# A change to a kernel

A Trainium2 kernel in raw Bass. Each change is traced through the code before it is run; then its result is given, and at the end why.

## The inputs

From the reference program:

~~~python
D_MODEL = 2048
BATCH = 1
SEQ = 128
DEPTH = 2
DEC_BATCH = 1
DEC_SEQ = 128
PAST_LEN = 128
GRID_W = 64
ROPE_THETA = 10000.0
Q_BLOCK = 128
EPS = 1e-6
HEAD_DIM = 128
N_EVEN = (DEPTH + 1) // 2
N_ODD = DEPTH // 2
DA_HEADS = 8
DA_SUB = HEAD_DIM // 2
GQ_HEADS = 8
GQ_KV_HEADS = 2
GQ_REP = GQ_HEADS // GQ_KV_HEADS
ML_HEADS = 8
ML_DK = 128
ML_DV = 128
ML_CHUNK = 64
ML_CONV = 3
MLA_HEADS = 8
MLA_Q_RANK = 512
MLA_KV_RANK = 256
MLA_NOPE = 128
MLA_ROPE = 64
MLA_V = 128
D_FF = 5632
FFN_CONV = 3
EVEN_WIDTHS = (DA_HEADS * HEAD_DIM, DA_HEADS * HEAD_DIM, DA_HEADS * HEAD_DIM,
               GQ_HEADS * HEAD_DIM, GQ_KV_HEADS * HEAD_DIM, GQ_KV_HEADS * HEAD_DIM)
ODD_WIDTHS = (ML_HEADS * ML_DK, ML_HEADS * ML_DK, ML_HEADS * ML_DV, ML_HEADS * ML_DV,
              4 * ML_HEADS, MLA_Q_RANK, MLA_KV_RANK, MLA_ROPE)
EVEN_IN = sum(EVEN_WIDTHS)
ODD_IN = sum(ODD_WIDTHS)
EVEN_MIX = DA_HEADS * HEAD_DIM + GQ_HEADS * HEAD_DIM
~~~

The reference program's inputs, by name, type and shape:

~~~text
x_prompt: float32 [1, 128, 2048]
x_sample: float32 [1, 128, 2048]
cache_da_k: float32 [1, 1, 8, 2, 128, 64]
cache_da_v: float32 [1, 1, 8, 128, 128]
cache_gq_k: float32 [1, 1, 2, 128, 128]
cache_gq_v: float32 [1, 1, 2, 128, 128]
cache_mla_ckv: float32 [1, 1, 128, 256]
cache_mla_kpe: float32 [1, 1, 128, 64]
state_ml_C: float32 [1, 1, 2, 8, 128, 128]
state_ml_n: float32 [1, 1, 2, 8, 128]
state_ml_m: float32 [1, 1, 2, 8]
c: float32 [1, 2048]
c_ctx: float32 [2048]
norm1_g: float32 [2, 2048]
norm2_g: float32 [2, 2048]
w_mod: float32 [2, 2048, 12288]
b_mod: float32 [2, 12288]
even_w_in: float32 [1, 2048, 4608]
even_w_out: float32 [1, 2048, 2048]
da_lambda: float32 [1, 4, 64]
da_subln_g: float32 [1, 128]
gq_q_norm_g: float32 [1, 128]
gq_k_norm_g: float32 [1, 128]
odd_w_in: float32 [1, 2048, 4960]
odd_w_out: float32 [1, 2048, 2048]
ml_conv_w: float32 [1, 3, 2048]
ml_conv_b: float32 [1, 2048]
ml_gate_b: float32 [1, 32]
ml_norm_g: float32 [1, 128]
mla_q_norm_g: float32 [1, 512]
mla_w_uq: float32 [1, 512, 1536]
mla_kv_norm_g: float32 [1, 256]
mla_w_ukv: float32 [1, 256, 2048]
ffn_w_up: float32 [2, 2048, 11264]
ffn_conv_w: float32 [2, 3, 11264]
ffn_conv_b: float32 [2, 11264]
ffn_w_down: float32 [2, 5632, 2048]
final_norm_g: float32 [2048]
~~~

## The kernel

This version passes the check below. Parts that the changes do not touch are left out, as marked.

~~~python
from contextlib import ExitStack
import concourse.bass as bass
import numpy as np
from concourse import mybir
F32 = mybir.dt.float32
F32R = mybir.dt.float32r
ALU = mybir.AluOpType
ACT = mybir.ActivationFunctionType
X_AXIS = mybir.AxisListType.X
P = 128
D = 2048
KD = D // P
T = 128
NT = 2 * T
DEPTH = 2
GRID_W = 64
EPS = 1e-6
HEADS = 8
KV_HEADS = 2
SUB = 64
Q_RANK, KV_RANK = 512, 256
NOPE = 128
D_FF = 5632
KF = D_FF // P
EVEN_TILES = 36
EVEN_ORDER = (8, 6, 7, 0, 2, 4, 1, 3, 5)
LAM_INIT = 0.8 - 0.6
MASKED = -1.0e30
RAW = 8
SPLIT = 4
CHUNKS = 2
SLABW = 512
# ... lines 33 to 38 stand in the diff
C_COS_SUB, C_SIN_SUB, C_COS_HD, C_SIN_HD = 512, 640, 768, 896
C_MASK = 1024
C_SEL = 1280
C_SUM = 1408
C_COLUMN = 1410
NCONST = 1441
QUAD = 32
QUADS = P // QUAD
def constants():
    c = np.zeros((P, NCONST), np.float32)
    c[:, C_IDENT:C_IDENT + P] = np.eye(P)
    c[:, C_ONES:C_ONES + P] = 1.0
    t = np.arange(T)
    for width, rot, cos, sin in ((SUB, C_ROT_SUB, C_COS_SUB, C_SIN_SUB), (P, C_ROT_HD, C_COS_HD, C_SIN_HD)):
        quarter = width // 4
        inv = np.float32(10000.0) ** (-np.arange(quarter, dtype=np.float32) / quarter)
        for f in range(P):
            g = f % width
            axis, half, j = g // (2 * quarter), (g // quarter) % 2, g % quarter
            pos = (t // GRID_W if axis == 0 else t % GRID_W).astype(np.float32)
            angle = pos * inv[j]
            c[f, cos:cos + T] = np.cos(angle)
            c[f, sin:sin + T] = np.sin(angle)
            if half == 0:
                c[f + quarter, rot + f] = -1.0
            else:
                c[f - quarter, rot + f] = 1.0
    c[:, C_MASK:C_MASK + T] = np.where(t[:, None] <= t[None, :], 0.0, MASKED)
    c[:, C_MASK + T:C_MASK + 2 * T] = np.where(t[:, None] >= t[None, :], 0.0, MASKED)
    for direction in range(2):
        for kind in range(2):
            for stream in range(2):
                for h in range(HEADS):
                    col = C_SEL + 16 * (4 * direction + 2 * kind + stream) + 8 * stream + h
                    c[16 * direction + 8 * kind + h, col] = 1.0
    c[:, C_COLUMN + 15] = 1.0
    return c
PARAMS = (
    ("b_mod", DEPTH * 6 * KD), ("norm1_g", DEPTH * KD), ("norm2_g", DEPTH * KD), ("final_norm_g", KD),
    ("ffn_conv_w", DEPTH * 3 * 2 * KF), ("ffn_conv_b", DEPTH * 2 * KF), ("ml_conv_w", 3 * 2 * HEADS),
    ("ml_conv_b", 2 * HEADS), ("c_ctx", KD), ("c", KD), ("da_subln_g", 1), ("gq_q_norm_g", 1),
    ("gq_k_norm_g", 1), ("ml_norm_g", 1), ("mla_q_norm_g", Q_RANK // P), ("mla_kv_norm_g", KV_RANK // P),
)
ODD_TAIL = ((4 * D // 2, 416), (4 * D // 2 + 416, 448))
PCOL = {}
_at = 0
for _name, _rows in PARAMS:
    PCOL[_name] = _at
    _at += _rows
NPAR = _at
def slabs_of(w, starts, width=SLABW):
    rows = w.reshape(-1, CHUNKS, P, w.shape[1]).transpose(0, 2, 1, 3)
    return np.ascontiguousarray(np.stack([rows[:, :, :, n:n + width] for n in starts]))
def laid_out(given):
    def features_first(a):
        return np.ascontiguousarray(np.moveaxis(a, -1, 0))
    out = {"constants": constants()}
    out["params"] = np.ascontiguousarray(np.concatenate([given[n].reshape(-1, P) for n, _ in PARAMS]).T)
    tokens = np.concatenate([given["x_prompt"][0], given["x_sample"][0]])
    out["x"] = np.ascontiguousarray(tokens.T.reshape(KD, P, NT).transpose(1, 0, 2))
    out["da_lambda"] = given["da_lambda"]
    da_k = given["cache_da_k"][0, 0].transpose(1, 3, 0, 2).reshape(P, HEADS, T)
    gq_k = features_first(given["cache_gq_k"][0, 0]).reshape(P, KV_HEADS, T)
    out["k_cache"] = np.ascontiguousarray(np.concatenate([da_k, gq_k], axis=1))
    values = np.concatenate([given["cache_da_v"][0, 0], given["cache_gq_v"][0, 0]])
    out["v_cache"] = np.ascontiguousarray(values.transpose(1, 0, 2))
    out["ckv_cache"] = np.ascontiguousarray(given["cache_mla_ckv"][0, 0].T.reshape(2, P, T).transpose(1, 0, 2))
    out["kpe_cache"] = np.ascontiguousarray(given["cache_mla_kpe"][0, 0].T)
    state = np.concatenate([given["state_ml_C"][0, 0], given["state_ml_n"][0, 0][..., None]], axis=-1)
    out["state"] = np.ascontiguousarray(state.reshape(2 * HEADS, P, P + 1).transpose(1, 0, 2))
    out["m0"] = np.concatenate([np.zeros((HEADS, 2), np.float32), given["state_ml_m"][0, 0].T])
    out["gate_b"] = given["ml_gate_b"].reshape(4 * HEADS, 1)
    out["w_mod"] = np.stack([slabs_of(w, range(0, 6 * D, SLABW)) for w in given["w_mod"]])
    out["even_w_in"] = slabs_of(given["even_w_in"][0], [SLABW * g for g in EVEN_ORDER])
    out["even_w_out"] = slabs_of(given["even_w_out"][0], range(0, D, SLABW))
    out["odd_w_in"] = slabs_of(given["odd_w_in"][0], range(0, 8 * SLABW, SLABW))
    for n, (n0, width) in enumerate(ODD_TAIL):
        out[f"odd_w_tail{n}"] = slabs_of(given["odd_w_in"][0], [n0], width)[0]
    out["odd_w_out"] = slabs_of(given["odd_w_out"][0], range(0, D, SLABW))
    ups = [n + half for n in range(0, D_FF, SLABW) for half in (0, D_FF)]
    for l in range(DEPTH):
        out[f"ffn_w_up{l}"] = slabs_of(given["ffn_w_up"][l], ups)
        out[f"ffn_w_down{l}"] = slabs_of(given["ffn_w_down"][l], range(0, D, SLABW))
    out["mla_w_uq"] = slabs_of(given["mla_w_uq"][0], range(0, 4 * 384, 384), 384)
    out["mla_w_ukv"] = slabs_of(given["mla_w_ukv"][0], range(0, D, SLABW))
    return out
class Tally:
    def __init__(self, sem):
        self.sem, self.base = sem, 0
    def at(self, n):
        return self.base + n
    def advance(self, n):
        self.base += n
def wait(eng, sem, value):
    if not isinstance(value, int) or value > 0:
        eng.wait_ge(sem, value)
class Phase:
    def __init__(self, load, iters, groups, per_group, mods=0, iter0=0, by_halves=True, one_bank=False, after_one_bank=False):
# ... lines 137 to 152 stand in the diff
        self.ends = [self.seq.index(("own", g, per_group - 1)) for g in range(groups)]
        self.mod_ends = [self.seq.index(("mod", j, MOD_SLABS - 1)) for j in range(mods)]
        self.by_halves = by_halves
        self.own0 = self.group0 = self.mod0 = self.half0 = 0
        self.slot0 = [0] * RAW
        self.before = [("own", 0)] * RAW
        self.next = None
    def own(self, i, o):
        return self.own0 + i * len(self.own_at) + o
    def mod_slab(self, i, m):
        return (self.mod0 + i * self.mods) * MOD_SLABS + m
    def used(self, i, s):
        if self.seq[s][0] == "own":
            return "own", self.own(i, self.own_at.index(s)) + 1
        return "mod", self.mod_slab(i, self.mod_at.index(s)) + 1
    def group(self, i, g):
        return self.group0 + i * self.groups + g
    def half(self, i, g):
        return self.half0 + i * self.groups + g
    def mod_group(self, i, j):
        return self.mod0 + i * self.mods + j
    def loads_of(self, slot):
        return (self.slabs - slot + RAW - 1) // RAW if self.slabs > slot else 0
    def mod_bank(self, j):
        return MOD_BANK if self.one_bank else MOD_BANK + j % 2
    def first_bank(self, g):
        return 2 * ((self.group0 + g) % 2)
def plan(phases):
    own = group = mod = half = 0
    held, last = [0] * RAW, [("own", 0)] * RAW
    for n, ph in enumerate(phases):
        ph.own0, ph.group0, ph.mod0, ph.half0 = own, group, mod, half
        ph.slot0, ph.before = list(held), list(last)
        assert ph.iters == 1 or ph.groups % 2 == 0
        for slot in range(RAW):
            k = ph.loads_of(slot)
            held[slot] += k * ph.iters
            if k:
                last[slot] = ph.used(ph.iters - 1, slot + RAW * (k - 1))
        own += ph.iters * len(ph.own_at)
        group += ph.iters * ph.groups
        mod += ph.iters * ph.mods
        half += ph.iters * ph.groups if ph.by_halves else 0
        ph.next = phases[n + 1] if n + 1 < len(phases) else None
    assert mod == DEPTH * MOD_GROUPS
def rolled(eng, iters, body):
    if iters == 1:
        body(0, True, True)
        return
    body(0, True, False)
    if iters > 2:
        with eng.Fori(1, iters - 1) as i:
            body(i, False, False)
    body(iters - 1, False, True)
def over(ap, n):
    return ap.unsqueeze(len(ap.shape)).broadcast_to([*ap.shape, n])
def trunk(nc, ins, outs):
    ctx = ExitStack()
    with ctx:
        def sb(name, shape, dt=F32, scope=ctx):
            return scope.enter_context(nc.sbuf_tensor(name, shape, dt))
        def tally(name):
            return Tally(ctx.enter_context(nc.semaphore(name)))
        raw = sb("raw", [P, RAW, CHUNKS, SLABW])
        w_hi = sb("w_hi", [P, SPLIT, CHUNKS, SLABW], F32R)
        w_lo = sb("w_lo", [P, SPLIT, CHUNKS, SLABW], F32R)
        x = sb("x", [P, KD, NT])
        const = sb("const", [P, NCONST])
        par = sb("par", [P, NPAR])
        mod = sb("mod", [P, DEPTH, 6 * KD, 2])
        norm_gain = sb("norm_gain", [P, DEPTH, 2, KD, 2])
        cond = sb("cond", [P, KD, QUAD])
        mod_rows = sb("mod_rows", [P, 2, SLABW])
        mod_sums = sb("mod_sums", [P, GROUP, 2])
        lam = sb("lam", [P, 1])
# ... lines 228 to 233 stand in the diff
        ident = const[:, C_IDENT:C_IDENT + P]
        ones = const[:, C_ONES:C_ONES + P]
        landed = [tally(f"landed{s}") for s in range(RAW)]
        hi_done = tally("hi_done")
        lo_done = tally("lo_done")
        slab_used = tally("slab_used")
        mod_used = tally("mod_used")
        half_ready = tally("half_ready")
        part_copied = tally("part_copied")
        summed = tally("summed")
        resid = tally("resid")
        squared = tally("squared")
        paired = tally("paired")
        folded = tally("folded")
        norm_summed = tally("norm_summed")
        norm_mean = tally("norm_mean")
        norm_root = tally("norm_root")
        norm_inv = tally("norm_inv")
        norm_spread = tally("norm_spread")
        normed = tally("normed")
        modulated = tally("modulated")
        xs_hi = tally("xs_hi")
        xs_lo = tally("xs_lo")
        rows_out = tally("rows_out")
        rows_turned = tally("rows_turned")
        mod_summed = tally("mod_summed")
        mod_done = tally("mod_done")
        tap = [tally(f"tap{n}") for n in range(3)]
        silu_done = tally("silu_done")
        act_done = tally("act_done")
        mov_hi = tally("mov_hi")
        mov_lo = tally("mov_lo")
        small_in = tally("small_in")
        tokens_in = tally("tokens_in")
        lam_in = tally("lam_in")
        state_in = tally("state_in")
        pool_step = tally("pool_step")
        stored = tally("stored")
        pe_step = tally("pe_step")
        act_step = tally("act_step")
        dve_step = tally("dve_step")
        def one(n):
            return n if isinstance(n, int) else bass.ds(n, 1)
        def slab_of(w, n, k):
            if isinstance(n, int):
                return w[n, k]
            return w[bass.ds(n, 1), k].rearrange("a p c n -> p (a c) n")
        def plain(w, first, groups_per_iter):
            def load(sp, slot, i, g, k):
                return sp.dma_start(raw[:, slot], slab_of(w, i * groups_per_iter + (g + first), k))
            return load
        def half_rows(w, first):
            def load(sp, slot, i, g, k):
                return sp.dma_start(raw[:, slot], slab_of(w, g, first + k))
            return load
        def odd_tail_load(sp, slot, i, g, k):
            return sp.dma_start(raw[:, slot, :, 0:ODD_TAIL[g][1]], ins[f"odd_w_tail{g}"][k])
        def uq_load(sp, slot, i, g, k):
            return sp.dma_start(raw[:, slot, :, 0:384], ins["mla_w_uq"][g, k])
        def ukv_load(sp, slot, i, g, k):
            return sp.dma_start(raw[:, slot], ins["mla_w_ukv"][2 * g + k, 0])
        KS = KD // CHUNKS
# ... lines 296 to 303 stand in the diff
            "odd_vo": Phase(plain(ins["odd_w_in"], 4, 4), 1, 4, KS, mods=2),
            "odd_tail": Phase(odd_tail_load, 1, 2, KS, by_halves=False),
            "uq": Phase(uq_load, 1, 4, Q_RANK // (P * CHUNKS), by_halves=False),
            "ukv": Phase(ukv_load, 1, 2, 2, by_halves=False),
            ("out", 1): Phase(plain(ins["odd_w_out"], 0, 2), 2, 2, KS),
            ("up", 1): Phase(plain(ins["ffn_w_up1"], 0, 2), 11, 2, KS),
        }
        for l in range(DEPTH):
            ph["down", l] = Phase(plain(ins[f"ffn_w_down{l}"], 0, 2), 2, 2, KF // CHUNKS)
        order = ["mod", "even_in", ("out_b", 0), ("out_a", 0), ("up", 0), ("up_end", 0), ("down", 0),
                 "odd_qk", "odd_vo", "odd_tail", "uq", "ukv", ("out", 1), ("up", 1), ("down", 1)]
        plan([ph[k] for k in order])
        def mod_columns(f, i, j):
            l = f.mod0 // MOD_GROUPS
            return l, GROUP * (f.mod_group(i, j) - l * MOD_GROUPS)
        def mod_load(sp, f, slot, i, j, k):
            l = f.mod0 // MOD_GROUPS
            return sp.dma_start(raw[:, slot], slab_of(ins["w_mod"][l], f.mod_group(i, j) - l * MOD_GROUPS, k))
        def load_slab(sp, f, i, s, in_slot_before):
            slot = s % RAW
            what, count = in_slot_before
            if what == "own":
                wait(sp, hi_done.sem, count)
                wait(sp, lo_done.sem, count)
            else:
                wait(sp, mod_used.sem, count)
            kind, g, k = f.seq[s]
            dma = f.load(sp, slot, i, g, k) if kind == "own" else mod_load(sp, f, slot, i, g, k)
            dma.then_inc(landed[slot].sem, 16)
        def sp_first(sp, f):
            if f is not None:
# ... lines 335 to 349 stand in the diff
            return landed[slot].sem, 16 * (f.slot0[slot] + i * f.loads_of(slot) + s // RAW + 1)
        def split_hi(act, f, i, o):
            q, s = f.own(i, o), f.own_at[o]
            act.wait_ge(*slab_landed(f, i, s))
            wait(act, slab_used.sem, q - SPLIT + 1)
            act.activation(w_hi[:, o % SPLIT], raw[:, s % RAW], ACT.Copy).then_inc(hi_done.sem, 1)
        def split_lo(dve, f, i, o):
            q, s = f.own(i, o), f.own_at[o]
            dve.wait_ge(hi_done.sem, q + 1)
            wait(dve, slab_used.sem, q - SPLIT + 1)
            dve.tensor_tensor(w_lo[:, o % SPLIT], raw[:, s % RAW], w_hi[:, o % SPLIT].bitcast(F32),
                              ALU.subtract).then_inc(lo_done.sem, 1)
        def split_stream(eng, f, split, places, also=None, left=(), beside=None):
            owns = len(f.own_at)
            def body(i, first, last):
                for s, (kind, g, k) in enumerate(f.seq):
                    run_pieces(f, places, i, s, first, left)
                    if kind == "mod":
                        continue
                    if beside and first:
                        beside(eng, f.own_at.index(s))
                    ahead = f.own_at.index(s) + SPLIT
                    if ahead < owns:
                        due = f, i, ahead
                    elif not last:
                        due = f, i + 1, ahead - owns
                    else:
                        due = f.next, 0, ahead - owns
                    if due[0] is not None:
                        split(eng, *due)
                        if also:
                            also(eng, *due)
            rolled(eng, f.iters, body)
            return left_over(f, places)
        def placed(f, pieces, mod_pieces):
            return [(end + d, piece, g)
                    for ends, all_ in ((f.ends, pieces), (f.mod_ends, mod_pieces))
                    for g, end in enumerate(ends) for d, piece in enumerate(all_) if piece is not None]
        def run_pieces(f, places, i, s, first, left=()):
            if first:
                for at, call in left:
                    if at == s or (s == f.slabs - 1 and at > s):
                        call()
            for at, piece, g in places:
                if at == s:
                    piece(i, g)
                elif at == s + f.slabs and not first:
                    piece(i - 1, g)
        def left_over(f, places):
            return [(s - f.slabs, lambda piece=piece, g=g: piece(f.iters - 1, g))
                    for s in range(f.slabs, 2 * f.slabs) for at, piece, g in places if at == s]
        def product_stream(pe, f, slab_products, left, beside=None, mod_steps=()):
            also = [lambda i, j, one=one: one(pe, f, i, j) for one in mod_steps] or [None]
            places = placed(f, [], [None, *also, None, lambda i, j: turn_mod(pe, f, i, j)])
            def body(i, first, last):
                for s, (kind, g, k) in enumerate(f.seq):
                    if kind == "mod":
                        pe.wait_ge(*slab_landed(f, i, s))
                        mod_products(pe, f, i, s, g, k).then_inc(mod_used.sem, 1)
                    else:
                        o = f.own_at.index(s)
                        pe.wait_ge(lo_done.sem, f.own(i, o) + 1)
                        if k == 0:
                            out = 2 * (f.group(i, g) - 1)
                            wait(pe, summed.sem, out - 1 if f.by_halves else out)
                        if f.by_halves:
                            products = slab_products(i, o, g, k, out if k == 0 else 0)
                        else:
                            products = slab_products(i, o, g, k)
                        products.then_inc(slab_used.sem, 1)
                    run_pieces(f, places, i, s, first, left)
                    if beside and first and kind == "own":
                        beside(pe, o)
            rolled(pe, f.iters, body)
            return left_over(f, places)
        def mod_products(pe, f, i, s, j, k):
            if k == 0:
                wait(pe, mod_done.sem, f.mod_group(i, j) - (0 if f.one_bank or f.after_one_bank and j == 0 else 1))
            for c in range(CHUNKS):
                n = CHUNKS * k + c
                quad = QUAD * (n % QUADS)
                mm = pe.matmul(banks[quad:quad + QUAD, f.mod_bank(j), :], cond[:, n, :], raw[:, s % RAW, c, :],
                               start=n < QUADS, stop=n >= KD - QUADS)
            return mm
        def copy_mod_rows(act, f, i, j):
            n = f.mod_group(i, j)
            act.wait_ge(mod_used.sem, f.mod_slab(i, MOD_SLABS * j + MOD_SLABS - 1) + 1)
# ... lines 437 to 444 left out
        def add_mod_bias(dve, f, i, j):
# ... lines 446 to 452 left out
            dve.tensor_tensor(mod[:, l, tiles_at(tile, GROUP), :], mod_sums[:],
# ... lines 454 to 475 left out
        def split_products(pe, f, operand, ready, left, beside=None, mod_steps=()):
            def one(i, o, g, k, out):
                ready(i, o)
                return tile_products(pe, o % SPLIT, f.first_bank(g), operand(o, k), k == 0, k == f.per_group - 1, out)
            return product_stream(pe, f, one, left, beside, mod_steps)
        with ExitStack() as scope:
# ... lines 482 to 485 left out
            with nc.Block() as block:
                @block.sync
                def _(sp):
                    sp.dma_start(par[:], ins["params"]).then_inc(small_in.sem, 16)
# ... lines 490 to 496 left out
                def _(act):
                    act.dma_start(const[:], ins["constants"]).then_inc(tokens_in.sem, 16)
                    act.dma_start(lam_rows[:], ins["da_lambda"].rearrange("a b c -> a (b c)")
                                  .broadcast_to([P, 4 * SUB])).then_inc(lam_in.sem, 16)
                    act.dma_start(x[:], ins["x"]).then_inc(tokens_in.sem, 16)
                    act.dma_start(m0[:], ins["m0"]).then_inc(state_in.sem, 16)
                    act.dma_start(gate_b[:], ins["gate_b"]).then_inc(state_in.sem, 16)
# ... lines 504 to 559 left out
        def squares_over(passes=1):
            for t, n in ((resid, 8 * passes), (squared, 8), (paired, 7), (folded, 8)):
                t.advance(n)
        def norm_before(l, n, xs, h, spread=0, between=None):
            gains, gain = norm_gain[:, l, n], par[:, PCOL[f"norm{n + 1}_g"] + l * KD:PCOL[f"norm{n + 1}_g"] + (l + 1) * KD]
            shifts, scales = mod[:, l, 3 * n * KD:(3 * n + 1) * KD, :], mod[:, l, (3 * n + 1) * KD:(3 * n + 2) * KD, :]
# ... lines 566 to 634 left out
        def project(phases, operands, act_pieces, dve_pieces, moving=(None, None, None, None), products=None,
# ... lines 636 to 649 left out
            def ready(pe, f, i, o):
                kind, g, k = f.seq[f.own_at[o]]
# ... lines 652 to 667 left out
            with nc.Block() as block:
# ... lines 669 to 712 left out
                def _(pe):
                    left = []
                    for n, f in enumerate(phases):
# ... lines 716 to 720 left out
                        own = products and products[n]
                        if own:
                            left = product_stream(pe, f, lambda i, s, g, k, f=f, own=own: own(pe, f, i, s, g, k), left,
# ... lines 724 to 733 left out
        def group_used(f, i, g):
            return f.own(i, f.per_group * (g + 1) - 1) + 1
# ... lines 736 to 742 left out
        def copy_out(dst, order=None):
            def piece(act, f, i, g):
                tile0 = GROUP * (order[g] if order else i * f.groups + g)
# ... lines 746 to 756 left out
        def fold_half(dve, sq, q, n, back=0):
# ... lines 758 to 762 left out
            dve.tensor_tensor(a, a, b, ALU.add).then_inc(paired.sem, 1)
            dve.wait_ge(paired.sem, paired.at(2 * q + n - (7 if back else 0)))
            dve.wait_ge(folded.sem, folded.at(2 * q + n - back))
            dve.tensor_tensor(sums[:], sums[:], a, ALU.add).then_inc(folded.sem, 1)
        def residual_pieces(tb, sq, gate, first=0, last=True):
            def add_half(dve, f, i, g, n):
                q = i * f.groups + g
# ... lines 770 to 781 left out
            def fold(dve, f, i, g):
                for n in range(2):
                    fold_half(dve, sq, i * f.groups + g, n)
            def square(act, f, i, g):
                if i == 0 and g == 0:
                    act.activation(spare[:], const[:, C_ONES:C_ONES + 1], ACT.Sqrt)
                for n in range(2):
                    square_half(act, sq, i * f.groups + g, n, first)
            return ([square], [add, fold]) if last else ([], [add])
# ... lines 791 to 816 left out
        def ffn(l):
            ups, down = [ph[k, l] for k in ("up", "up_end") if (k, l) in ph], ph["down", l]
            with ExitStack() as scope:
# ... lines 820 to 845 left out
                def chunk0(s):
                    return CHUNKS * (s % down.per_group)
                def slot_of(s):
                    return slice(CHUNKS * (s % SPLIT), CHUNKS * (s % SPLIT) + CHUNKS)
                def moving_hi(act, f, i, s):
                    if s < f.per_group and isinstance(i, int) and i == 0:
# ... lines 852 to 854 left out
                def moving_lo(dve, f, i, s):
                    dve.wait_ge(mov_hi.sem, mov_hi.at(i * f.slabs + s + 1))
# ... lines 857 to 859 left out
                act_resid, dve_resid = residual_pieces(tb, sq, mod[:, l, 5 * KD:6 * KD, :])
                project([*ups, down], [lambda s, k: xs[:, CHUNKS * k:CHUNKS * k + CHUNKS]] * len(ups)
# ... lines 862 to 864 left out
                        moving=(down, moving_hi, moving_lo,
                                lambda pe, f, i, s: pe.wait_ge(mov_lo.sem, mov_lo.at(i * f.slabs + s + 1))),
# ... lines 867 to 871 left out
                mov_hi.advance(down.iters * down.slabs)
                mov_lo.advance(down.iters * down.slabs)
                squares_over()
        def out_projection(l, mix):
            f = ph["out", l]
            with ExitStack() as scope:
# ... lines 878 to 880 left out
                act_pieces, dve_pieces = residual_pieces(tb, sq, mod[:, l, 2 * KD:3 * KD, :])
# ... lines 882 to 1135 left out
        def even_layer(l):
            QA, KA, VA, QB, KB, VB = 0, 8, 16, 24, 32, 34
            VA_P, VB_P, VA_S, VB_S = 0, 8, 10, 18
            SCORE_BANK, TURN_BANK, MISC_BANK = 5, 6, 7
            fm, fe, fb, fa = (ph[k] for k in ("mod", "even_in", ("out_b", 0), ("out_a", 0)))
            IN_SLABS, OUT_SLABS = len(fe.own_at), len(fb.own_at)
            with ExitStack() as scope:
# ... lines 1143 to 1182 left out
                misc = sorted(misc + [(unit["value"], "value", u, None) for u, unit in enumerate(units)],
                              key=lambda m: m[0])
# ... lines 1185 to 1301 left out
                def value_products(pe, u):
# ... lines 1303 to 1307 left out
                    for m in range(w.shape[1] // P):
                        j, c = divmod(m, chunks)
                        if not unit["da"]:
                            own, cached = turned[:, (VB_P, VB_S)[stream] + unit["g"]], kv_cache[:, 1, HEADS + unit["g"]]
                        else:
                            h = 4 * unit["half"] + (2 * unit["pair"] + j if stream == 0 else unit["head"])
                            own, cached = turned[:, (VA_P, VA_S)[stream] + h], kv_cache[:, 1, h]
                        mm = pe.matmul(banks[:, MISC_BANK, P * j:P * j + P], cached if stream and c == 0 else own,
# ... lines 1316 to 1460 left out
                def mix_ready(eng, pair):
                    eng.wait_ge(slab_used.sem, fe.own(0, IN_SLABS))
# ... lines 1463 to 1490 left out
                def on_pool(pool):
                    pool.dma_start(kv_cache[:, 0], ins["k_cache"]).then_inc(cache_in.sem, 16)
                    pool.dma_start(kv_cache[:, 1], ins["v_cache"]).then_inc(cache_in.sem, 16)
# ... lines 1494 to 1527 left out
                norm = norm_before(l, 0, xs, qkv[:, 0:KD], spread=fm.iters * fm.mods,
                                   between=(lambda act, b: split_hi(act, fe, 0, b), lambda dve, b: split_lo(dve, fe, 0, b)))
                b_act, b_dve = residual_pieces(tb, sq, mod[:, l, 2 * KD:3 * KD, :], 0, False)
                a_act, a_dve = residual_pieces(tb, sq, mod[:, l, 2 * KD:3 * KD, :], 8, True)
# ... lines 1532 to 1548 left out
        def mlstm(kq, prj, gates, mix):
            R = 2 * HEADS
            NEG_M, Z, A_, EM, WG = range(5)
            with ExitStack() as scope:
# ... lines 1553 to 1563 left out
                with ExitStack() as inner:
# ... lines 1565 to 1572 left out
                    with nc.Block() as block:
                        @block.sync
                        def _(sp):
                            sp.dma_start(c0[:], ins["state"]).then_inc(small_in.sem, 16)
# ... lines 1577 to 1816 left out
        def latent_attention(prj, mix):
            KEYS = 3 * T
            with ExitStack() as scope:
# ... lines 1820 to 1824 left out
                with ExitStack() as inner:
# ... lines 1826 to 1830 left out
                    def load_cache(sp):
                        sp.dma_start(cached[:], ins["ckv_cache"]).then_inc(small_in.sem, 16)
                        sp.dma_start(kp[:, NT:KEYS], ins["kpe_cache"]).then_inc(small_in.sem, 16)
# ... lines 1834 to 1919 left out
        def odd_layer(l):
            with ExitStack() as outer:
                mix = sb("mix1", [P, 2 * HEADS, NT], scope=outer)
                with ExitStack() as scope:
                    prj = sb("prj", [P, 23, NT], scope=scope)
                    gates = sb("gates", [4 * HEADS, NT], scope=scope)
                    with ExitStack() as rec:
                        kq = sb("kq", [P, 2 * HEADS, NT], scope=rec)
                        with ExitStack() as inner:
# ... lines 1929 to 1932 left out
                            def column(base):
                                return lambda f, i, g, t: par[:, tiles_at(base + GROUP * (i * f.groups + g) + t, 1)]
# ... lines 1935 to 2008 left out
INPUTS = ("x_prompt", "x_sample", "cache_da_k", "cache_da_v", "cache_gq_k", "cache_gq_v", "cache_mla_ckv",
          "cache_mla_kpe", "state_ml_C", "state_ml_n", "state_ml_m", "c", "c_ctx", "norm1_g", "norm2_g", "w_mod",
          "b_mod", "even_w_in", "even_w_out", "da_lambda", "da_subln_g", "gq_q_norm_g", "gq_k_norm_g", "odd_w_in",
# ... lines 2012 to 2025 left out
def kernel(**inputs):
# ... lines 2027 to 2029 left out
    arrays, ins, outs = {}, {}, {}
    given = {name: np.ascontiguousarray(inputs[name]) for name in INPUTS}
    for name, a in laid_out(given).items():
        arrays[f"in_{name}"] = a
        ins[name] = nc.dram_tensor(f"in_{name}", a.shape, mybir.dt.from_np(a.dtype), kind="ExternalInput").ap()
    for name, shape in OUTPUTS:
        outs[name] = nc.dram_tensor(f"out_{name}", shape, F32, kind="ExternalOutput").ap()
    trunk(nc, ins, outs)
    r = run_bass_kernel_spmd(nc, [arrays], core_ids=[0])
    return returned({name: r.results[0][f"out_{name}"] for name, _ in OUTPUTS})
~~~

## The check

Each version is built for the chip and then run in the instruction-level simulator with its race detector on. The run must end, and the outputs must be finite and agree with the reference within bounds. A version can fail by a data race, a semaphore race, a deadlock, NaN or inf, wrong values, a read of memory that it has not written, or a refusal by the build. The simulator fills memory that was never written with NaN and refuses most reads of bytes that still belong to an earlier tile.

## Change 1, to the kernel above

~~~diff
--- before.py
+++ after.py
@@ -33,6 +33,7 @@
 GROUP = SLABW // P
 MOD_SLABS = KD // CHUNKS
 BATCH = 4
+LEAD_COLUMNS = 48
 MOD_GROUPS = 6 * D // SLABW
 MOD_BANK, SPREAD_BANK, SUM_BANK = 4, 6, 7
 C_IDENT, C_ONES, C_ROT_SUB, C_ROT_HD = 0, 128, 256, 384
@@ -137,16 +138,12 @@
         self.load, self.iters, self.groups, self.per_group, self.mods, self.iter0 = \
             load, iters, groups, per_group, mods, iter0
         self.one_bank, self.after_one_bank = one_bank, after_one_bank
-        self.seq = []
-        for g in range(max(groups, mods)):
-            own = [("own", g, k) for k in range(per_group)] if g < groups else []
-            mod = [("mod", g, k) for k in range(MOD_SLABS)] if g < mods else []
-            if own and mod:
-                run = MOD_SLABS * BATCH // per_group
-                for n in range(per_group // BATCH):
-                    self.seq += own[BATCH * n:BATCH * n + BATCH] + mod[run * n:run * n + run]
-            else:
-                self.seq += own + mod
+        own = [("own", g, k) for g in range(groups) for k in range(per_group)]
+        mod = [("mod", g, k) for g in range(mods) for k in range(MOD_SLABS)]
+        self.paired = bool(own and mod)
+        self.seq = [] if self.paired else own + mod
+        for n in range(0, len(own) if self.paired else 0, BATCH):
+            self.seq += own[n:n + BATCH] + mod[n:n + BATCH]
         self.slabs = len(self.seq)
         self.own_at = [s for s, slab in enumerate(self.seq) if slab[0] == "own"]
         self.mod_at = [s for s, slab in enumerate(self.seq) if slab[0] == "mod"]
@@ -228,6 +225,7 @@
         sums = sb("sums", [P, NT])
         rt = sb("rt", [P, 2])
         spare = sb("spare", [P, 1])
+        lead = sb("lead", [P, LEAD_COLUMNS])
         gate_b = sb("gate_b", [4 * HEADS, 1])
         m0 = sb("m0", [2 * HEADS, 2])
         banks = ctx.enter_context(nc.psum_tensor("banks", [P, 8, 512], F32))
@@ -296,8 +294,8 @@
         ph = {
             "mod": Phase(None, 4, 0, 0, mods=2),
             "even_in": Phase(plain(ins["even_w_in"], 0, 9), 1, 9, KS, mods=8, one_bank=True),
-            ("out_b", 0): Phase(half_rows(ins["even_w_out"], KS // 2), 1, 4, KS // 2),
-            ("out_a", 0): Phase(half_rows(ins["even_w_out"], 0), 1, 4, KS // 2, mods=4, after_one_bank=True),
+            ("out_b", 0): Phase(half_rows(ins["even_w_out"], KS // 2), 1, 4, KS // 2, mods=2, one_bank=True),
+            ("out_a", 0): Phase(half_rows(ins["even_w_out"], 0), 1, 4, KS // 2, mods=2, after_one_bank=True),
             ("up", 0): Phase(plain(ins["ffn_w_up0"], 0, 2), 2, 2, KS, mods=2),
             ("up_end", 0): Phase(plain(ins["ffn_w_up0"], 4, 2), 9, 2, KS, mods=2, iter0=2),
             "odd_qk": Phase(plain(ins["odd_w_in"], 0, 2), 2, 2, KS, mods=2),
@@ -335,15 +333,16 @@
                 for s in range(min(RAW, f.slabs)):
                     load_slab(sp, f, 0, s, f.before[s])
         def sp_stream(sp, f):
+            def earlier(s):
+                return s - RAW + 0.5 if f.paired and f.seq[s % f.slabs][0] == "own" and s + BATCH < 2 * f.mods * MOD_SLABS else s
             def body(i, first, last):
-                for s in range(RAW, f.slabs):
-                    load_slab(sp, f, i, s, f.used(i, s - RAW))
+                for s in sorted(range(RAW, f.slabs if last else f.slabs + RAW), key=earlier):
+                    if s < f.slabs:
+                        load_slab(sp, f, i, s, f.used(i, s - RAW))
+                    else:
+                        load_slab(sp, f, i + 1, s - f.slabs, f.used(i, s - RAW))
                 if last:
                     sp_first(sp, f.next)
-                else:
-                    for s in range(RAW):
-                        newest = s + RAW * (f.loads_of(s) - 1)
-                        load_slab(sp, f, i + 1, s, f.used(i, newest))
             rolled(sp, f.iters, body)
         def slab_landed(f, i, s):
             slot = s % RAW
~~~

### Trace

1. The diff, hunk by hunk.
   - `LEAD_COLUMNS = 48` is a new constant.
   - `Phase.__init__` builds `self.seq` from flat own and mod lists in runs of BATCH = 4, and sets `self.paired`.
   - `lead = sb("lead", [P, LEAD_COLUMNS])` is a new SBUF tensor of 192 bytes per partition.
   - `out_b` gains mods=2 with `one_bank=True`. `out_a` drops from mods=4 to mods=2. PSUM banks 4 and 5, `mod_used` and `mod_done` are involved.
   - `sp_stream` sorts its loads by `earlier`, and the loads for iteration i+1 now come from the same loop with `f.used(i, s - RAW)`. `raw`, `landed`, `hi_done`, `lo_done` and `mod_used` are involved.

2. The new sequence. MOD_SLABS = KD // CHUNKS = 16 // 2 = 8. For `even_in` there are 72 own and 64 mod slabs. The old loop gave own 4, mod 4 twice for g = 0..7, then 8 own. The new loop at n = 0, 4, ..., 60 gives own[n:n+4] + mod[n:n+4], then own 64..71 alone: the same 136 slabs in the same order. `up`, `up_end` and `odd_qk` have 16 own and 16 mod per trip, unchanged. `odd_vo` has 32 own and 16 mod, unchanged. Could any mod be dropped because mod is longer than own? `out_b` and `out_a` each have 16 own and 16 mod, so every slab is taken.

3. Mod totals. Layer 0: 4*2 + 8 + 2 + 2 + 2*2 = 24. Layer 1: 9*2 + 2*2 + 2 = 24. `assert mod == DEPTH * MOD_GROUPS` asks for 48 and holds. By the end of `out_a`, 20 groups have been issued, as before. The norm before the FFN takes tiles 48..79, which are groups 12..19, so the same number is due at the same boundary. The gate at 5*KD, groups 20..23, still falls in `up`.

4. Banks. Does a mod product in `out_b` touch bank 5, `SCORE_BANK`? `mod_bank` returns `MOD_BANK if self.one_bank`, so it stays on 4. At k == 0 its wait is for `mod_done` at the full `mod_group`, so all earlier groups have finished with bank 4. `out_a` with j = 0 subtracts 0 through `after_one_bank`, so group 18 waits for 18 done; j = 1 uses bank 5 and waits for 18. Which mod steps and attention units run beside `out_b` is in lines left out, so those interactions stay open.

5. `lead` has no reader or writer in the printed lines. Its growth is 192 bytes per partition, and the total cannot be formed from what is printed.

6. The sorted loads in a paired phase. For `even_in`, own 8..11 have keys 0.5..3.5, own 16..19 have 8.5..11.5, mods 12..15 have 12..15, own 24..27 have 16.5..19.5. The order is 8-11, 16-19, 12-15, 24-27, 20-23. Does own 16 precede its slot's previous load? Slot 0 had slab 8, already issued, and the wait is on `hi_done` and `lo_done` of slab 8, own index 4, so at least 5.
   - Can that close a cycle with the postponed mods 12..15? Own indices 4..7 are split at stream positions 0..3 and need `slab_used` of at least 1..4, which are products at PE positions 0..3. These lie before position 12 on PE.
   - A middle trip: own 64..67 need slabs 56..59 split, which happens at positions 48..51 and needs products there. The postponed mods are 60..63, after those positions. No cycle appears in these lines.
   - The last trip: own 120..123 pass the test (123 + 4 < 128). Slabs 128..135 keep key s; 132..135 wait on mods 124..127, already issued.

7. The iteration boundary for `up`. It has 32 slabs, so range(8, 40). For s = 32..39 the test `s + BATCH < 32` is false, so keys are s. Slab 0 of trip i+1 goes to slot 0 and waits on slab 24, which is in slot 0. The old code's `newest` was 0 + 8*3 = 24. They agree because 32 is a multiple of RAW. The phases of 16 slabs ("mod", `("out", 1)`, `("up", 1)`) agree as well: slab 0 waits on slab 8.

8. Is every rolled phase a multiple of 8 slabs? `ph["down", l] = Phase(..., 2, 2, KF // CHUNKS)`: KF = 5632 // 128 = 44, per_group = 22, slabs = 44, iters = 2. 44 % 8 = 4. The slot is set afresh each trip by `slot = s % RAW` in `load_slab`.
   - `loads_of(0)` = (44 - 0 + 7) // 8 = 6, so slot 0 last holds slab 40. Slots 1, 2, 3 last hold 41, 42, 43. `loads_of(4)` = 47 // 8 = 5, so slot 4 last holds 36.
   - The removed code computed `newest = s + RAW * (f.loads_of(s) - 1)` = 40 for s = 0.
   - The new code at s = 44 calls `load_slab(sp, f, 1, 0, f.used(0, 36))`. The target is slot 0; the waits are `hi_done` and `lo_done` at own(0, 36) + 1.
   - Slab 36 lives in slot 4. Slot 0 holds slab 40, whose split comes four counts later, at own(0, 40) + 1.

9. Does another wait protect slot 0? On SP the order in trip 0 is 36, 37, ..., 43, then 44. `down` has no mods, so `earlier` returns s. Slab 40 was issued after slab 32 was split. Slab 44 needs counts of 37 only; slabs 45, 46, 47 need 38, 39, 40. None needs slab 40's DMA to have landed or its splits to have read it. `split_hi` and `split_lo` of slab 40 read `raw[:, 0]`, and nothing orders those reads before the new write. The two loads of slot 0 may both be in flight: the Trainium skill's DMA page says that two DMAs through the same engine or queue are not ordered, and that only the completion semaphore orders them. So there is a write against write, and a write against the reads of both splits, on `raw[:, 0]` through `raw[:, 3]`.

10. The semaphore side. Both loads add 16 to `landed[0]`. The wait for slab 40 is 16 * (slot0 + 6), and the second load's increments can help fill that count. The same DMA page warns of two DMAs in flight sharing one semaphore. This is a second symptom of the same missing wait. Slots 4..7 are late but safe: slab 4 of trip 1 waits on slab 40, later than 36.

11. Forecast. The sorting and mod redistribution hold in the printed lines, with the attention beside `out_b` unseen. The fault is at the first `("down", 0)` trip boundary, where slabs 0..3 of trip 1 are loaded over slabs 40..43 of trip 0 with waits on 36..39. The missing order exists on every schedule. The conflicting accesses to `raw` should be met as a data race; the mixed count on `landed` ranks behind it, and wrong values behind both.

Verdict before the run: it fails with a data race (chance of passing: 4 in 100).

### Result

The version failed with a data race.

~~~text
RaceCondition: Single-core race (core 0)
WRITE(raw) without proper synchronization with prior op WRITE(raw) that updates landed0 to 1328, but this WRITE only waited on landed0 >= 1312. Both are SDMA packets (numbered per (queue, engine) ring, over the whole run, in the order their producers registered them): prior is packets on HWDGE queue of SP (qSPDynamicHW) engines 0,1,2,3,4,5,6,7,8,9,10,11,12,13,14,15 (#657 on engine 0); current is packets on HWDGE queue of SP (qSPDynamicHW) engines 0,1,2,3,4,5,6,7,8,9,10,11,12,13,14,15 (#661 on engine 0): same ring (engine 0), but no packet from #657 up to (not including) #661 carries DMB or WB, [cut]
Prior Instruction I-6915 :  SP DMACopy wait:S[lo_done]>=313 out=[dt.float32@raw_set:[[8192, 128], [1, 1024]]] in=[dt.float32@in_ffn_w_down0_set+5242880:[[1024, 128], [1, 1024]]] queue=qSPDynamicHW mode=Copy oob_is_err=True cce_op=AluOpType.bypass single_packet=False ant_dge_precooked=True  update:S[landed0]+=16
Current Instruction I-6927 :  SP DMACopy wait:S[lo_done]>=317 out=[dt.float32@raw_set:[[8192, 128], [1, 1024]]] in=[dt.float32@in_ffn_w_down0_set+5767168:[[1024, 128], [1, 1024]]] queue=qSPDynamicHW mode=Copy oob_is_err=True cce_op=AluOpType.bypass single_packet=False ant_dge_precooked=True  update:S[landed0]+=16
~~~

## Trying a fix

Steps 8 and 9 found this. With `own0` = 280, I-6915 waits for 280 + 33 = 313 and loads slab 40; I-6927 waits for 317, slab 36's count, and needs 321. Slot 0 had 77 loads, so 1328 is slab 40's landing and 1312 slab 32's.

~~~diff
--- before.py
+++ after.py
@@ -341,5 +341,7 @@
                         load_slab(sp, f, i, s, f.used(i, s - RAW))
                     else:
-                        load_slab(sp, f, i + 1, s - f.slabs, f.used(i, s - RAW))
+                        ahead = s - f.slabs
+                        newest = ahead + RAW * (f.loads_of(ahead) - 1)
+                        load_slab(sp, f, i + 1, ahead, f.used(i, newest))
                 if last:
                     sp_first(sp, f.next)
~~~

Slabs 0..3 of the next `down` trip now wait for the splits of slabs 40..43, and slabs 4..7 for 36..39, in both layers. Trips of 16 or 32 slabs keep their waits. Slab 40 is issued before slab 44 and its split needs no later load, so no cycle arises. The sorted loads and the moved mod groups got past layer 0's earlier phases; the chief risk left is a fault in the odd layer or beyond that this race hid. Chance of passing: 88 in 100.

The patched version passed the check.

The passing run confirms the cause and that no second fault lay behind it for the check; the patched version was not run on a chip. The patch cures the fault: the next trip's loads wait for the last user of their own slot. It adds no order beyond what the kernel had before the change and keeps the sorted loads and moved mod groups. The same line also mends `("down", 1)`, so no other printed place is left.

## Why change 1 failed

The last user of a slot across a trip boundary is 8 slabs back only if `f.slabs` is a multiple of `RAW`, because `load_slab` restarts `slot = s % RAW` in each trip. The deleted `else` block protected these lines by computing `newest` per slot. A chip would be harmed too: by the code, nothing holds the new load until the splits of the old slab have read `raw`.

The trace in hindsight. The forecast was right, by the right cause. Steps 8 and 9 decided it, and both hold. The second symptom, in step 10, is absent from the patched version, since the wait for slab 40's splits implies that slab 40 has landed. Steps 4 and 5 left the attention beside `out_b` and the SBUF total to left-out lines; the patched version keeps both edits and passed, which settles them for the check.

To carry over. When a per-trip ring reload is folded into one loop with a "previous user is RAW back" rule, check for every rolled phase that its slab count is a multiple of the ring size, or that the slot index continues across trips instead of restarting.
